# A change to a kernel

A Trainium2 kernel in Tile for eight cores. Each change is traced through the code before it is run; then its result is given, and at the end why.

## The inputs

From the reference program:

~~~python
D_MODEL = 1024
BATCH = 1
SEQ = 256
DEPTH = 2
CHUNK = 64
WINDOW = 128
WIN_CHUNKS = WINDOW // CHUNK
WIN_KEYS = WIN_CHUNKS * CHUNK
ATTN_WIDTH = D_MODEL // 2
POOL_WIDTH = D_MODEL - ATTN_WIDTH
HEAD_DIM = 64
N_Q_HEADS = ATTN_WIDTH // HEAD_DIM
N_KV_HEADS = 2
Q_PER_KV = N_Q_HEADS // N_KV_HEADS
KV_WIDTH = N_KV_HEADS * HEAD_DIM
POOL_WINDOWS = (2, 4, 8, 16)
N_POOL_GROUPS = len(POOL_WINDOWS)
POOL_GROUP_WIDTH = POOL_WIDTH // N_POOL_GROUPS
IN_WIDTH = ATTN_WIDTH + 2 * KV_WIDTH + POOL_WIDTH
D_FF = 2816
N_EXPERTS = 8
TOP_K = 2
N_DENSE = (DEPTH + 1) // 2
N_MOE = DEPTH // 2
RMS_EPS = 1e-6
kernel_name = "hybrid_swa_sink_pool_moe_sandwich"
_drawn_inputs = setup_float32
def setup_float32(seed: int = 0) -> dict:
    key = jax.random.key(0)
    ks = jax.random.split(key, 20)
    f = jnp.float32
    def nrm(k, shape, fan_in):
        return jax.random.normal(k, shape, f) * (fan_in ** -0.5)
    def gain(k, shape):
        return 1.0 + 0.1 * jax.random.normal(k, shape, f)
    return {
        "x": jax.random.normal(ks[0], (BATCH, SEQ, D_MODEL), f),
        "pre_mix_gain": gain(ks[1], (DEPTH, D_MODEL)),
        "w_in": nrm(ks[2], (DEPTH, D_MODEL, IN_WIDTH), D_MODEL),
        "attn_sinks": jax.random.normal(ks[3], (DEPTH, N_Q_HEADS), f),
        "pool_w": nrm(ks[4], (DEPTH, N_POOL_GROUPS, POOL_GROUP_WIDTH, POOL_GROUP_WIDTH), POOL_GROUP_WIDTH),
        "pool_scale": gain(ks[5], (DEPTH, POOL_WIDTH)),
        "attn_out_gain": gain(ks[6], (DEPTH, ATTN_WIDTH)),
        "pool_out_gain": gain(ks[7], (DEPTH, POOL_WIDTH)),
        "w_out": nrm(ks[8], (DEPTH, D_MODEL, D_MODEL), D_MODEL),
        "post_mix_gain": gain(ks[9], (DEPTH, D_MODEL)),
        "pre_ffn_gain": gain(ks[10], (DEPTH, D_MODEL)),
        "post_ffn_gain": gain(ks[11], (DEPTH, D_MODEL)),
        "dense_w_gate": nrm(ks[12], (N_DENSE, D_MODEL, D_FF), D_MODEL),
        "dense_w_up": nrm(ks[13], (N_DENSE, D_MODEL, D_FF), D_MODEL),
        "dense_w_down": nrm(ks[14], (N_DENSE, D_FF, D_MODEL), D_FF),
        "moe_router": nrm(ks[15], (N_MOE, D_MODEL, N_EXPERTS), D_MODEL),
        "moe_w_gate": nrm(ks[16], (N_MOE, N_EXPERTS, D_MODEL, D_FF), D_MODEL),
        "moe_w_up": nrm(ks[17], (N_MOE, N_EXPERTS, D_MODEL, D_FF), D_MODEL),
        "moe_w_down": nrm(ks[18], (N_MOE, N_EXPERTS, D_FF, D_MODEL), D_FF),
    }
def setup_float32(seed=0):
    import zlib
    import numpy as np
    out = dict(_drawn_inputs(seed))
    spreads = {}
    factors = {}
    for name, (base, spread) in spreads.items():
        noise = np.random.default_rng([zlib.crc32(name.encode()), seed]).standard_normal(out[name].shape)
        drawn = base * np.exp(spread * noise) if base else spread * noise
        out[name] = __import__('jax').numpy.asarray(drawn.astype(out[name].dtype))
    for name, factor in factors.items():
        out[name] = (out[name] * factor).astype(out[name].dtype)
    return out
def setup_inputs():
    return {k: jnp.asarray(v).astype(jnp.bfloat16) for k, v in setup_float32(0).items()}
~~~

## The kernel

This version passes the check below.

~~~python
import ml_dtypes
import numpy as np
from concourse import bass, mybir
BF = mybir.dt.bfloat16
F16 = mybir.dt.float16
F32 = mybir.dt.float32
ACT = mybir.ActivationFunctionType
ALU = mybir.AluOpType
AX = mybir.AxisListType
C8 = ("core_a", "core_b", "hbm")
G8 = [list(range(8))]
EPS = 1e-6
CAP = 128
FF = 2816
ASC = 2.0**-6
def input_shard_spec():
    return {
        "pool_w": (None, ("core_a", "core_b"), None, "hbm"),
        "pool_scale": (None, C8),
        "attn_sinks": (None, C8),
        "dense_w_gate": (None, None, C8),
        "dense_w_up": (None, None, C8),
        "dense_w_down": (None, C8, None),
        "moe_w_gate": (None, C8, None, None),
        "moe_w_up": (None, C8, None, None),
        "moe_w_down": (None, C8, None, None),
    }
def _tables():
    p = np.arange(128)
    bias = np.zeros((8, 128, 384), np.float32)
    for h in range(8):
        slope = 2.0 ** -(h + 1)
        for a, off in ((0, 0), (1, 128)):
            nk = 128 if a == 0 else 256
            t = a * 128 + p[:, None]
            s = np.arange(nk)[None, :]
            n = t // 64
            ok = (s // 64 == n) | (s // 64 == n - 1)
            bias[h, :, off : off + nk] = np.where(ok, -slope * np.abs(t - s), -1e30)
    pt = np.zeros((8, 128, 384), np.float32)
    for c in range(8):
        w = (2, 4, 8, 16)[c // 2]
        t = np.arange(256)
        cnt = np.minimum(t + 1, w)
        m = ((t[None, :] - t[:, None] >= 0) & (t[None, :] - t[:, None] < w)) / cnt[None, :]
        m = m - np.eye(256)
        pt[c, :, 0:256] = m[0:128, :]
        pt[c, :, 256:384] = m[128:256, 128:256]
    c16 = np.zeros((128, 128 + 64), np.float32)
    c16[:, 0:128] = np.eye(128)
    for a in range(2):
        for i in range(16):
            c16[p % 16 == i, 128 + a * 32 + a * 16 + i] = 1.0 / ASC
    cb = np.zeros((128, 384), np.float32)
    cb[:, 0:128] = (p[:, None] // 64) == (p[None, :] // 64)
    cb[:, 128:256] = p[:, None] < p[None, :]
    cb[:, 256:384] = 1.0
    c32 = np.zeros((128, 128 + CAP), np.float32)
    c32[:, 0:128] = (p[:, None] % 32) == (p[None, :] % 32)
    c32[:, 128:] = np.arange(CAP)[None, :]
    return (
        bias.astype(ml_dtypes.bfloat16),
        pt.astype(np.float16),
        c16.astype(np.float16),
        cb.astype(ml_dtypes.bfloat16),
        c32,
    )
def kernel(tc, ins, outs):
    nc = tc.nc
    out = outs[0]
    tb_bias, tb_pt, tb_16, tb_b, tb_32 = [nc.inline_tensor(t, name=f"tab{i}") for i, t in enumerate(_tables())]
    pid = nc.sync.partition_id()
    with tc.sbuf_pool(name="sb", bufs=1) as sb, tc.psum_pool(name="ps", bufs=1) as ps:
        def bank(k, name, dt=F32, cols=512):
            return ps.tile([128, cols], dt, name=name, tag=f"b{k}")
        nc.scalar.preload_act_table_set("natural_log_exp_and_others")
        epst = sb.tile([128, 1], F32, name="epst")
        nc.vector.memset(epst[:], EPS)
        x0 = sb.tile([128, 2, 1024], BF, name="x0", tag="big", bufs=5)
        xsrc = ins["x"][0].rearrange("(a p) d -> p a d", p=128)
        nc.sync.dma_start(out=x0[:, 0], in_=xsrc[:, 0])
        nc.scalar.dma_start(out=x0[:, 1], in_=xsrc[:, 1])
        c16 = sb.tile([128, 192], F16, name="c16")
        nc.scalar.dma_start(out=c16[:], in_=tb_16[:, :])
        ident = c16[:, 0:128]
        gp = sb.tile([128, 8], F32, name="gp")
        with nc.allow_non_contiguous_dma(reason="small"):
            nc.gpsimd.dma_start(out=gp[:], in_=ins["pre_mix_gain"][0].rearrange("(k p) -> p k", p=128))
        def load_win(l):
            w = sb.tile([128, 8, 320], BF, name=f"win{l}", tag="win", bufs=2)
            src = ins["w_in"][l].rearrange("(k p) f -> p k f", p=128)
            nc.sync.dma_start(out=w[:, :, 0:64], in_=src[:, :, bass.ds(pid * 64, 64)])
            nc.sync.dma_start(out=w[:, :, 64:128], in_=src[:, :, bass.ds((pid // 4) * 64 + 512, 64)])
            nc.sync.dma_start(out=w[:, :, 128:192], in_=src[:, :, bass.ds((pid // 4) * 64 + 640, 64)])
            nc.sync.dma_start(out=w[:, :, 192:320], in_=src[:, :, bass.ds((pid // 2) * 128 + 768, 128)])
            return w
        def load_wout(l):
            w = sb.tile([128, 8, 1024], BF, name=f"wout{l}", tag="wout")
            nc.sync.dma_start(out=w[0:64], in_=ins["w_out"][l, 0:512].rearrange("(r p) f -> p r f", p=64))
            nc.sync.dma_start(out=w[64:128], in_=ins["w_out"][l, 512:1024].rearrange("(r p) f -> p r f", p=64))
            return w
        win = [load_win(0)]
        c32 = sb.tile([128, 128 + CAP], F32, name="c32")
        nc.scalar.dma_start(out=c32[:], in_=tb_32[:, :])
        cb = sb.tile([128, 384], BF, name="cb")
        nc.scalar.dma_start(out=cb[:], in_=tb_b[:, :])
        bias = sb.tile([128, 384], BF, name="bias")
        nc.sync.dma_start(out=bias[:], in_=tb_bias[bass.ds(pid, 1)].rearrange("o p f -> p (o f)"))
        pt = sb.tile([128, 384], F16, name="pt")
        nc.sync.dma_start(out=pt[:], in_=tb_pt[bass.ds(pid, 1)].rearrange("o p f -> p (o f)"))
        poolw = sb.tile([128, 2, 64], BF, name="poolw")
        psc = sb.tile([128, 2], F32, name="psc")
        snk = sb.tile([128, 2], F32, name="snk")
        yg = sb.tile([128, 2, 8], F32, name="yg")
        with nc.allow_non_contiguous_dma(reason="small"):
            nc.scalar.dma_start(out=poolw[:], in_=ins["pool_w"].rearrange("l o p f -> p l (o f)"))
            nc.gpsimd.dma_start(out=snk[:], in_=ins["attn_sinks"].rearrange("l o -> o l").broadcast_to([128, 2]))
            nc.gpsimd.dma_start(out=psc[64:128], in_=ins["pool_scale"].rearrange("l p -> p l"))
            for l in range(2):
                nc.gpsimd.dma_start(out=yg[0:64, l], in_=ins["attn_out_gain"][l].rearrange("(r p) -> p r", p=64))
                nc.gpsimd.dma_start(out=yg[64:128, l], in_=ins["pool_out_gain"][l].rearrange("(r p) -> p r", p=64))
        wout = [load_wout(0)]
        xo_b = sb.tile([128, 256], BF, name="xo_b")
        for j in range(4):
            nc.sync.dma_start(
                out=xo_b[j * 32 : (j + 1) * 32, :], in_=ins["x"][0, bass.ds(pid * 32, 32), j * 256 : (j + 1) * 256]
            )
        gL = {}
        def load_gain(key, l):
            g = sb.tile([128, 256], BF, name=f"g_{key}{l}")
            for j in range(4):
                nc.scalar.dma_start(
                    out=g[j * 32 : (j + 1) * 32, :],
                    in_=ins[key][l : l + 1, j * 256 : (j + 1) * 256].broadcast_to([32, 256]),
                )
            gL[key, l] = g
        load_gain("post_mix_gain", 0)
        load_gain("pre_ffn_gain", 0)
        load_gain("post_ffn_gain", 0)
        dg = sb.tile([128, 8, 352], BF, name="dg", tag="dgu", bufs=2)
        nc.sync.dma_start(out=dg[:], in_=ins["dense_w_gate"][0].rearrange("(k p) f -> p k f", p=128))
        du = sb.tile([128, 8, 352], BF, name="du", tag="dgu", bufs=2)
        nc.sync.dma_start(out=du[:], in_=ins["dense_w_up"][0].rearrange("(k p) f -> p k f", p=128))
        dd = sb.tile([128, 3, 1024], BF, name="dd", tag="dd")
        nc.sync.dma_start(out=dd[:, 0:2], in_=ins["dense_w_down"][0, 0:256].rearrange("(k p) f -> p k f", p=128))
        nc.sync.dma_start(out=dd[0:96, 2], in_=ins["dense_w_down"][0, 256:352])
        load_gain("pre_mix_gain", 1)
        win.append(load_win(1))
        wout.append(load_wout(1))
        load_gain("post_mix_gain", 1)
        load_gain("pre_ffn_gain", 1)
        load_gain("post_ffn_gain", 1)
        wr = sb.tile([128, 8, 8], BF, name="wr")
        with nc.allow_non_contiguous_dma(reason="small"):
            nc.scalar.dma_start(out=wr[:], in_=ins["moe_router"][0].rearrange("(k p) e -> p k e", p=128))
        CH = [(0, 6), (6, 12), (12, 17), (17, 22)]
        wg = [sb.tile([128, 8, (e - b) * 128], BF, name=f"wg{b}") for b, e in CH]
        wu = [sb.tile([128, 8, (e - b) * 128], BF, name=f"wu{b}") for b, e in CH]
        WD = [(0, 3, "wdp", 1), (3, 2, "dgu", 2), (5, 2, "dgu", 2), (7, 3, "dd", 1), (10, 2, "win", 2), (12, 2, "win", 2), (14, 8, "wout", 1)]
        sg = ins["moe_w_gate"][0, 0].rearrange("(k p) f -> p k f", p=128)
        su = ins["moe_w_up"][0, 0].rearrange("(k p) f -> p k f", p=128)
        sd = ins["moe_w_down"][0, 0].rearrange("(k p) f -> p k f", p=128)
        for c, (b, e) in enumerate(CH):
            f = slice(b * 128, e * 128)
            nc.sync.dma_start(out=wg[c][:, 0:4], in_=sg[:, 0:4, f])
            nc.sync.dma_start(out=wg[c][:, 4:8], in_=sg[:, 4:8, f])
            nc.sync.dma_start(out=wu[c][:, 0:4], in_=su[:, 0:4, f])
            nc.sync.dma_start(out=wu[c][:, 4:8], in_=su[:, 4:8, f])
        wd = {}
        for b, n, tag, nb in WD:
            w = sb.tile([128, n, 1024], BF, name=f"wd{b}", tag=tag, bufs=nb)
            for i in range(n):
                wd[b + i] = w[:, i]
            for i in range(0, n, 2):
                e = min(n, i + 2)
                nc.sync.dma_start(out=w[:, i:e], in_=sd[:, b + i : b + e])
        n_id = [0]
        def t(shape, dt, tag):
            n_id[0] += 1
            return sb.tile(shape, dt, name=f"{tag}_{n_id[0]}", tag=tag)
        def bcast(dst, src, tag, **kw):
            with tc.collective(replica_groups=G8, shared_outs=[dst], sems=1) as cc:
                (r,) = cc.sems
                inc = cc.remote_dma_broadcast_einops(dst, src, remote_sem=r, **kw)
                cc.wait_inc(r, inc, acquire=[dst])
        def inv_sqrt(src, scale, shape, tag):
            ln = t(shape, F32, tag + "_ln")
            nc.scalar.activation(ln[:], src, ACT.Ln, scale=scale, bias=epst[:])
            r = t(shape, F32, tag)
            nc.scalar.activation(r[:], ln[:], ACT.Exp, scale=-0.5)
            return r
        def row_rstd(src):
            sq = t([128, 256], BF, "junk")
            ss = t([128, 1], F32, "ss")
            nc.scalar.activation(sq[:], src, ACT.Square, accum_out=ss[:])
            pss = bank(7, f"pss{n_id[0]}")
            nc.tensor.matmul(pss[:, 0:1], lhsT=c32[:, 0:128], rhs=ss[:], start=True, stop=True)
            return inv_sqrt(pss[:, 0:1], 1.0 / 1024, [128, 1], "rstd")
        def add_normed(x_old, f, key, l, odt=F32):
            r = row_rstd(f)
            rg = t([128, 256], F32, "rg")
            nc.vector.scalar_tensor_tensor(rg[:], f, r[:, 0:1], gL[key, l][:], op0=ALU.mult, op1=ALU.mult)
            xn = t([128, 256], odt, f"x{key}{l}")
            nc.vector.tensor_tensor(xn[:], rg[:], x_old, op=ALU.add)
            return xn
        def normed_h(x, key, l):
            r = row_rstd(x[:])
            h = t([128, 256], F16, f"h{key}{l}")
            nc.vector.scalar_tensor_tensor(h[:], x[:], r[:, 0:1], gL[key, l][:], op0=ALU.mult, op1=ALU.mult)
            return h
        def own_T(h, tag):
            pT = bank(6, f"pT{tag}", F16, 256)
            for c2 in range(2):
                nc.tensor.transpose(pT[:, c2 * 128 : (c2 + 1) * 128], h[:, c2 * 128 : (c2 + 1) * 128], ident)
            hT = t([128, 256], F16, f"hTo{tag}")
            nc.vector.tensor_copy(hT[:], pT[:, 0:256])
            return hT
        def gather_T(hT, tag):
            hA = sb.tile([128, 8, 256], F16, name=f"hA{tag}", tag="big", bufs=5)
            bcast(hA[:], hT[:], tag, repeat="R p f -> S p R f")
            return hA
        def mix(l, rhs, proj_vu, x_old):
            w = win[l]
            pqk = bank(0, f"pqk{l}")
            for k in range(8):
                nc.tensor.matmul(pqk[:, 0:256], lhsT=w[:, k, 0:128], rhs=rhs(k), start=(k == 0), stop=(k == 7))
            pvu = bank(1, f"pvu{l}")
            proj_vu(pvu, w)
            qT = t([64, 256], F16, f"qT{l}")
            kT = t([64, 256], F16, f"kT{l}")
            nc.scalar.activation(qT[:], pqk[0:64, 0:256], ACT.Copy, scale=0.125)
            nc.vector.tensor_copy(kT[:], pqk[64:128, 0:256])
            vu = t([128, 2, 192], F16, f"vu{l}")
            nc.scalar.copy(vu[:, 0], pvu[:, 0:192])
            nc.vector.tensor_copy(vu[:, 1], pvu[:, 192:384])
            ppool = bank(6, f"ppool{l}")
            nc.tensor.matmul(ppool[:, 0:256], lhsT=vu[:, 0, 64:192], rhs=pt[:, 0:256], start=True, stop=False)
            nc.tensor.matmul(ppool[:, 128:256], lhsT=vu[:, 1, 64:192], rhs=pt[:, 256:384], start=False, stop=True)
            y = t([128, 8, 32], F16, f"y{l}")
            prob = []
            for a in range(2):
                nk = 128 * (a + 1)
                s = bank(2 + a, f"s{l}{a}")
                nc.tensor.matmul(s[:, 0:nk], lhsT=ident, rhs=bias[:, a * 128 : a * 128 + nk], start=True, stop=False)
                nc.tensor.matmul(s[:, 0:nk], lhsT=qT[:, a * 128 : (a + 1) * 128], rhs=kT[:, 0:nk], start=False, stop=True)
                m = t([128, 1], F32, f"m{a}")
                nc.vector.reduce_max(m[:], s[:, 0:nk], axis=AX.X)
                nm = t([128, 1], F32, f"nm{a}")
                nc.vector.tensor_scalar(nm[:], m[:], snk[:, l : l + 1], -1.0, op0=ALU.max, op1=ALU.mult)
                e = t([128, 256], F16, f"e{a}")
                sm = t([128, 1], F32, f"sm{a}")
                nc.scalar.activation(e[:, 0:nk], s[:, 0:nk], ACT.Exp, bias=nm[:], accum_out=sm[:])
                es = t([128, 1], F32, f"es{a}")
                nc.scalar.activation(es[:], snk[:, l : l + 1], ACT.Exp, bias=nm[:])
                den = t([128, 1], F32, f"den{a}")
                nc.vector.tensor_tensor(den[:], sm[:], es[:], op=ALU.add)
                ri = t([128, 1], F32, f"ri{a}")
                nc.vector.reciprocal(ri[:], den[:])
                pr = t([128, 256], F16, f"pr{a}")
                nc.vector.tensor_scalar(pr[:, 0:nk], e[:, 0:nk], ri[:, 0:1], None, op0=ALU.mult)
                prob.append(pr)
            pooled = t([128, 256], F16, f"pooled{l}")
            nc.scalar.copy(pooled[:], ppool[:, 0:256])
            pyp = bank(5, f"pyp{l}")
            nc.tensor.matmul(pyp[64:128, 0:256], lhsT=poolw[:, l, :], rhs=pooled[:], start=True, stop=True)
            yv = y[:].rearrange("p s t -> p (s t)")
            nc.vector.tensor_scalar(yv[64:128], pyp[64:128, 0:256], psc[64:128, l : l + 1], None, op0=ALU.mult)
            ppT = bank(4, f"ppT{l}", F16, 384)
            nc.tensor.transpose(ppT[:, 0:128], prob[0][:, 0:128], ident)
            for b in range(2):
                nc.tensor.transpose(ppT[:, 128 + b * 128 : 256 + b * 128], prob[1][:, b * 128 : (b + 1) * 128], ident)
            pT = t([128, 384], F16, f"pT{l}")
            nc.vector.tensor_copy(pT[:, 0:128], ppT[:, 0:128])
            nc.scalar.copy(pT[:, 128:384], ppT[:, 128:384])
            pya = bank(0, f"pya{l}")
            nc.tensor.matmul(pya[0:64, 0:128], lhsT=vu[:, 0, 0:64], rhs=pT[:, 0:128], start=True, stop=True)
            for b in range(2):
                nc.tensor.matmul(
                    pya[0:64, 128:256], lhsT=vu[:, b, 0:64], rhs=pT[:, 128 + b * 128 : 256 + b * 128], start=(b == 0), stop=(b == 1)
                )
            nc.vector.tensor_copy(yv[0:64], pya[0:64, 0:256])
            yr = t([128, 8, 32], F16, f"yr{l}")
            bcast(yr[:], y[:], f"y{l}", rearrange="R p S f -> S p R f")
            sq = t([128, 8, 32], BF, "ysq")
            nc.scalar.activation(sq[:], yr[:], ACT.Square)
            pss = bank(7, f"pyss{l}")
            for r in range(8):
                nc.tensor.matmul(pss[:, 0:32], lhsT=cb[:, 0:128], rhs=sq[:, r, :], start=(r == 0), stop=(r == 7))
            ygd = t([128, 8, 32], F32, "ygd")
            nc.vector.tensor_tensor(ygd[:], yr[:], yg[:, l, :].unsqueeze(2).broadcast_to([128, 8, 32]), op=ALU.mult)
            rs = inv_sqrt(pss[:, 0:32], 1.0 / 512, [128, 32], "yrs")
            yn = t([128, 8, 32], F16, "yn")
            nc.vector.tensor_tensor(yn[:], ygd[:], rs[:].unsqueeze(1).broadcast_to([128, 8, 32]), op=ALU.mult)
            po = bank(1, f"po{l}")
            for r in range(8):
                for j in range(4):
                    nc.tensor.matmul(
                        po[j * 32 : (j + 1) * 32, 0:256],
                        lhsT=yn[:, r, :],
                        rhs=wout[l][:, r, j * 256 : (j + 1) * 256],
                        start=(r == 0),
                        stop=(r == 7),
                        tile_position=(0, j * 32),
                    )
            return add_normed(x_old, po[:, 0:256], "post_mix_gain", l)
        def scatter_sum(part, tag):
            rv = sb.tile([128, 2, 1024], F16, name=f"rv{tag}", tag="big", bufs=5)
            bcast(rv[:], part[:], f"rv{tag}", rearrange="R (S i) a f -> S (R i) a f")
            pf = bank(2, f"pf{tag}")
            for a in range(2):
                for j in range(4):
                    nc.tensor.matmul(
                        pf[j * 32 : (j + 1) * 32, 0:256],
                        lhsT=c16[:, 128 + a * 32 : 160 + a * 32],
                        rhs=rv[:, a, j * 256 : (j + 1) * 256],
                        start=(a == 0),
                        stop=(a == 1),
                        tile_position=(0, j * 32),
                    )
            return pf[:, 0:256]
        ss0 = sb.tile([128, 2], F32, name="ss0")
        h0 = sb.tile([128, 2, 1024], F16, name="h0", tag="big", bufs=5)
        hT0 = sb.tile([128, 8, 256], F16, name="hT0", tag="big", bufs=5)
        nc.scalar.activation(h0[:, 0], x0[:, 0], ACT.Square, accum_out=ss0[:, 0:1])
        nc.vector.scalar_tensor_tensor(
            h0[:, 1], x0[:, 1], 1.0, x0[:, 1], op0=ALU.mult, op1=ALU.mult, accum_out=ss0[:, 1:2]
        )
        rs0 = inv_sqrt(ss0[:], 1.0 / 1024, [128, 2], "rs0")
        hh0 = sb.tile([128, 2, 1024], F16, name="hh0", tag="big", bufs=5)
        for a in range(2):
            nc.vector.tensor_scalar(hh0[:, a], x0[:, a], rs0[:, a : a + 1], None, op0=ALU.mult)
        pt0 = [bank(a, f"pt0{a}", F16, 1024) for a in range(2)]
        for a in range(2):
            for k in range(8):
                nc.tensor.transpose(pt0[a][:, k * 128 : (k + 1) * 128], hh0[:, a, k * 128 : (k + 1) * 128], ident)
                if k % 2:
                    nc.vector.tensor_scalar(
                        hT0[:, k, a * 128 : (a + 1) * 128], pt0[a][:, k * 128 : (k + 1) * 128], gp[:, k : k + 1], None, op0=ALU.mult
                    )
                else:
                    nc.scalar.activation(
                        hT0[:, k, a * 128 : (a + 1) * 128], pt0[a][:, k * 128 : (k + 1) * 128], ACT.Copy, scale=gp[:, k : k + 1]
                    )
        def proj_vu0(pvu, w):
            for a in range(2):
                for k in range(8):
                    nc.tensor.matmul(
                        pvu[:, a * 192 : (a + 1) * 192],
                        lhsT=hT0[:, k, a * 128 : (a + 1) * 128],
                        rhs=w[:, k, 128:320],
                        start=(k == 0),
                        stop=(k == 7),
                    )
        x1 = mix(0, lambda k: hT0[:, k, :], proj_vu0, xo_b[:])
        hF = gather_T(own_T(normed_h(x1, "pre_ffn_gain", 0), "f0"), "f0")
        def nat(hA, k):
            j, c2 = k // 2, k % 2
            return hA[:, :, c2 * 128 + j * 32 : c2 * 128 + (j + 1) * 32]
        nc.scalar.preload_act_table_set("silu_and_others")
        actT = sb.tile([128, 3, 256], F16, name="dact")
        for m in range(3):
            n = 128 if m < 2 else 96
            pgu = bank(3 + m, f"pgu{m}")
            for wi, ww in enumerate((dg, du)):
                for k in range(8):
                    nc.tensor.matmul(
                        pgu[0:n, wi * 256 : (wi + 1) * 256],
                        lhsT=ww[:, k, m * 128 : m * 128 + n],
                        rhs=nat(hF, k),
                        start=(k == 0),
                        stop=(k == 7),
                    )
            th = t([128, 256], F32, "th")
            nc.scalar.activation(th[0:n], pgu[0:n, 0:256], ACT.Silu)
            for a in range(2):
                nc.vector.scalar_tensor_tensor(
                    actT[0:n, m, a * 128 : (a + 1) * 128].rearrange("p (r i) -> p r i", r=8),
                    th[0:n].rearrange("p (r b i) -> p b r i", r=8, b=2)[:, a],
                    ASC,
                    pgu[0:n, 256:512].rearrange("p (r b i) -> p b r i", r=8, b=2)[:, a],
                    op0=ALU.mult,
                    op1=ALU.mult,
                )
        nc.scalar.preload_act_table_set("natural_log_exp_and_others")
        part0 = sb.tile([128, 2, 1024], F16, name="part0", tag="big", bufs=5)
        for a in range(2):
            for hf in range(2):
                pd = bank((0, 1, 6, 7)[a * 2 + hf], f"pd{a}{hf}")
                for m in range(3):
                    n = 128 if m < 2 else 96
                    nc.tensor.matmul(
                        pd[:],
                        lhsT=actT[0:n, m, a * 128 : (a + 1) * 128],
                        rhs=dd[0:n, m, hf * 512 : (hf + 1) * 512],
                        start=(m == 0),
                        stop=(m == 2),
                    )
                if hf:
                    nc.scalar.copy(part0[:, a, hf * 512 : (hf + 1) * 512], pd[:])
                else:
                    nc.vector.tensor_copy(part0[:, a, hf * 512 : (hf + 1) * 512], pd[:])
        x2 = add_normed(x1[:], scatter_sum(part0, "0"), "post_ffn_gain", 0)
        hM = gather_T(own_T(normed_h(x2, "pre_mix_gain", 1), "m1"), "m1")
        def proj_vu1(pvu, w):
            for a in range(2):
                for k in range(8):
                    o = (k % 2) * 128 + (k // 2) * 32
                    for r in range(4):
                        nc.tensor.matmul(
                            pvu[r * 32 : (r + 1) * 32, a * 192 : (a + 1) * 192],
                            lhsT=hM[:, a * 4 + r, o : o + 32],
                            rhs=w[:, k, 128:320],
                            start=(k == 0),
                            stop=(k == 7),
                            tile_position=(0, r * 32),
                        )
        x3 = mix(1, lambda k: nat(hM, k), proj_vu1, x2[:])
        h = normed_h(x3, "pre_ffn_gain", 1)
        hTo = own_T(h, "e")
        hall = sb.tile([128, 2, 1024], F16, name="hall", tag="big", bufs=5)
        with tc.collective(replica_groups=G8, shared_outs=[hall[:]], sems=1) as cc:
            (r,) = cc.sems
            inc = 0
            for j in range(4):
                inc += cc.remote_dma_broadcast_einops(
                    hall[:, :, j * 256 : (j + 1) * 256],
                    h[j * 32 : (j + 1) * 32, :],
                    remote_sem=r,
                    repeat="R (a i) c -> S (R i) a c",
                    sizes={"a": 2},
                )
            cc.wait_inc(r, inc, acquire=[hall[:]])
        pl = bank(7, "pl")
        for k in range(8):
            j, c2 = k // 2, k % 2
            o = c2 * 128 + j * 32
            nc.tensor.matmul(pl[0:32, 0:8], lhsT=hTo[:, o : o + 32], rhs=wr[:, k, :], start=(k == 0), stop=(k == 7))
        lg = sb.tile([32, 8], F32, name="lg")
        nc.vector.tensor_copy(lg[:], pl[0:32, 0:8])
        mx = sb.tile([32, 8], F32, name="mx")
        nc.vector.max(mx[:], lg[:])
        nmx = sb.tile([32, 1], F32, name="nmx")
        nc.vector.tensor_scalar(nmx[:], mx[:, 0:1], -1.0, None, op0=ALU.mult)
        ex = sb.tile([32, 8], F32, name="ex")
        nc.scalar.activation(ex[:], lg[:], ACT.Exp, bias=nmx[:])
        nc.scalar.preload_act_table_set("silu_and_others")
        gm = sb.tile([32, 8], F32, name="gm")
        dn = sb.tile([32, 1], F32, name="dn")
        nc.vector.scalar_tensor_tensor(gm[:], lg[:], mx[:, 1:2], ex[:], op0=ALU.is_ge, op1=ALU.mult, accum_out=dn[:])
        rdn = sb.tile([32, 1], F32, name="rdn")
        nc.vector.reciprocal(rdn[:], dn[:])
        gt = sb.tile([32, 8], F32, name="gt")
        nc.vector.tensor_scalar(gt[:], gm[:], rdn[:, 0:1], None, op0=ALU.mult)
        ge = sb.tile([128, 2], F32, name="ge")
        bcast(ge[:], gt[:], "ge", rearrange="R (a i) S -> S (R i) a", sizes={"a": 2})
        mk = sb.tile([128, 2], BF, name="mk")
        nc.vector.tensor_scalar(mk[:], ge[:], 0.0, None, op0=ALU.is_gt)
        ppos = bank(7, "ppos")
        nc.tensor.matmul(ppos[:, 0:2], lhsT=cb[:, 128:256], rhs=mk[:], start=True, stop=False)
        nc.tensor.matmul(ppos[:, 1:2], lhsT=cb[:, 256:384], rhs=mk[:, 0:1], start=False, stop=True)
        pos = sb.tile([128, 2], F32, name="pos")
        nc.vector.tensor_copy(pos[:], ppos[:, 0:2])
        sel = sb.tile([128, 2, CAP], F16, name="sel")
        selg = sb.tile([128, 2, CAP], F16, name="selg")
        mk32 = sb.tile([128, 2], F32, name="mk32")
        nc.vector.tensor_copy(mk32[:], mk[:])
        for a in range(2):
            nc.vector.tensor_scalar(
                sel[:, a], c32[:, 128 : 128 + CAP], pos[:, a : a + 1], mk32[:, a : a + 1], op0=ALU.is_equal, op1=ALU.mult
            )
        hg = sb.tile([128, 8, CAP], F16, name="hg")
        for b in range(2):
            pg = bank(b, f"pg{b}")
            for k in range(4):
                for a in range(2):
                    nc.tensor.matmul(
                        pg[:, k * CAP : (k + 1) * CAP],
                        lhsT=hall[:, a, (b * 4 + k) * 128 : (b * 4 + k + 1) * 128],
                        rhs=sel[:, a],
                        start=(a == 0),
                        stop=(a == 1),
                    )
            if b:
                nc.scalar.copy(hg[:, 4:8], pg[:, 0 : 4 * CAP])
            else:
                nc.vector.tensor_copy(hg[:, 0:4], pg[:, 0 : 4 * CAP])
        for a in range(2):
            nc.vector.tensor_scalar(
                selg[:, a], c32[:, 128 : 128 + CAP], pos[:, a : a + 1], ge[:, a : a + 1], op0=ALU.is_equal, op1=ALU.mult
            )
        psT = bank(7, "psT", F16, 256)
        for a in range(2):
            nc.tensor.transpose(psT[0:CAP, a * 128 : (a + 1) * 128], selg[:, a], ident)
        sT = sb.tile([128, 2, 128], F16, name="sT")
        nc.vector.tensor_copy(sT[0:CAP], psT[0:CAP, 0:256])
        act = sb.tile([128, 22, CAP], F16, name="mact")
        py = [bank(4 + hf, f"py{hf}") for hf in range(2)]
        groups = [(0, 4), (4, 4), (8, 4), (12, 4), (16, 4), (20, 2)]
        for gi, (m0, gn) in enumerate(groups):
            pgt = bank(gi % 2, f"pgt{gi}")
            put = bank(2 + gi % 2, f"put{gi}")
            for pp, ww in ((pgt, wg), (put, wu)):
                for q in range(gn):
                    m = m0 + q
                    c = next(i for i, (b, e) in enumerate(CH) if b <= m < e)
                    o = (m - CH[c][0]) * 128
                    for k in range(8):
                        nc.tensor.matmul(
                            pp[:, q * CAP : (q + 1) * CAP], lhsT=ww[c][:, k, o : o + 128], rhs=hg[:, k], start=(k == 0), stop=(k == 7)
                        )
            n = gn * CAP
            th = t([128, 4 * CAP], F32, "mth")
            nc.scalar.activation(th[:, 0:n], pgt[:, 0:n], ACT.Silu)
            nc.vector.scalar_tensor_tensor(
                act[:, m0 : m0 + gn].rearrange("p m c -> p (m c)"), th[:, 0:n], ASC, put[:, 0:n], op0=ALU.mult, op1=ALU.mult
            )
            for q in range(gn):
                m = m0 + q
                for hf in range(2):
                    nc.tensor.matmul(
                        py[hf][0:CAP, :], lhsT=act[:, m], rhs=wd[m][:, hf * 512 : (hf + 1) * 512], start=(m == 0), stop=(m == 21)
                    )
        nc.scalar.preload_act_table_set("natural_log_exp_and_others")
        ye = sb.tile([128, 1024], F16, name="ye")
        nc.vector.tensor_copy(ye[0:CAP, 0:512], py[0][0:CAP, :])
        nc.scalar.copy(ye[0:CAP, 512:1024], py[1][0:CAP, :])
        part1 = sb.tile([128, 2, 1024], F16, name="part1", tag="big", bufs=5)
        for a in range(2):
            for hf in range(2):
                pq = bank(a * 2 + hf, f"pq{a}{hf}")
                nc.tensor.matmul(pq[:], lhsT=sT[0:CAP, a], rhs=ye[0:CAP, hf * 512 : (hf + 1) * 512], start=True, stop=True)
                if hf:
                    nc.scalar.copy(part1[:, a, hf * 512 : (hf + 1) * 512], pq[:])
                else:
                    nc.vector.tensor_copy(part1[:, a, hf * 512 : (hf + 1) * 512], pq[:])
        x4 = add_normed(x3[:], scatter_sum(part1, "1"), "post_ffn_gain", 1, odt=BF)
        ob = sb.tile([128, 2, 1024], BF, name="ob", tag="big", bufs=5)
        with tc.collective(replica_groups=G8, shared_outs=[ob[:]], sems=1) as cc:
            (r,) = cc.sems
            inc = 0
            for j in range(4):
                inc += cc.remote_dma_broadcast_einops(
                    ob[:, :, j * 256 : (j + 1) * 256],
                    x4[j * 32 : (j + 1) * 32, :],
                    remote_sem=r,
                    repeat="R (a i) c -> S (R i) a c",
                    sizes={"a": 2},
                )
            cc.wait_inc(r, inc, acquire=[ob[:]])
        ov = out[0].rearrange("(r a i) d -> a r i d", r=8, a=2)
        nc.sync.dma_start(out=ov[0], in_=ob[:, 0])
        nc.scalar.dma_start(out=ov[1], in_=ob[:, 1])
~~~

## The check

Each version is built for the chip and then run in the instruction-level simulator with its race detector on. The run must end, and the outputs must be finite and agree with the reference within bounds. A version can fail by a data race, a semaphore race, a deadlock, NaN or inf, wrong values, a read of memory that it has not written, or a refusal by the build. The simulator fills memory that was never written with NaN and refuses most reads of bytes that still belong to an earlier tile. Tile gives a tile its slot at its first write; tiles of one tag take their slots in the order in which the code first writes them, while other ready work may be reordered; a deadlock over slots is found when the kernel is built.

## Change 1, to the kernel above

~~~diff
--- before.py
+++ after.py
@@ -70,12 +70,16 @@
     out = outs[0]
     tb_bias, tb_pt, tb_16, tb_b, tb_32 = [nc.inline_tensor(t, name=f"tab{i}") for i, t in enumerate(_tables())]
     pid = nc.sync.partition_id()
-    with tc.sbuf_pool(name="sb", bufs=1) as sb, tc.psum_pool(name="ps", bufs=1) as ps:
+    with tc.sbuf_pool(name="sb", bufs=1) as sb, tc.psum_pool(name="ps", bufs=1) as ps, tc.manual_schedule():
         def bank(k, name, dt=F32, cols=512):
             return ps.tile([128, cols], dt, name=name, tag=f"b{k}")
         nc.scalar.preload_act_table_set("natural_log_exp_and_others")
         epst = sb.tile([128, 1], F32, name="epst")
         nc.vector.memset(epst[:], EPS)
+        def after(dma, ins):
+            tc.add_manual_dep(
+                dma.ins, ins.ins.name, mybir.DependencyInfo(mybir.DependencyClass.Sync, mybir.DependencyReason.DATA), reason="pacing"
+            )
         x0 = sb.tile([128, 2, 1024], BF, name="x0", tag="big", bufs=5)
         xsrc = ins["x"][0].rearrange("(a p) d -> p a d", p=128)
         nc.sync.dma_start(out=x0[:, 0], in_=xsrc[:, 0])
@@ -89,91 +93,98 @@
         def load_win(l):
             w = sb.tile([128, 8, 320], BF, name=f"win{l}", tag="win", bufs=2)
             src = ins["w_in"][l].rearrange("(k p) f -> p k f", p=128)
-            nc.sync.dma_start(out=w[:, :, 0:64], in_=src[:, :, bass.ds(pid * 64, 64)])
+            d = nc.sync.dma_start(out=w[:, :, 0:64], in_=src[:, :, bass.ds(pid * 64, 64)])
             nc.sync.dma_start(out=w[:, :, 64:128], in_=src[:, :, bass.ds((pid // 4) * 64 + 512, 64)])
             nc.sync.dma_start(out=w[:, :, 128:192], in_=src[:, :, bass.ds((pid // 4) * 64 + 640, 64)])
             nc.sync.dma_start(out=w[:, :, 192:320], in_=src[:, :, bass.ds((pid // 2) * 128 + 768, 128)])
-            return w
+            win.append(w)
+            return d
         def load_wout(l):
             w = sb.tile([128, 8, 1024], BF, name=f"wout{l}", tag="wout")
-            nc.sync.dma_start(out=w[0:64], in_=ins["w_out"][l, 0:512].rearrange("(r p) f -> p r f", p=64))
-            nc.sync.dma_start(out=w[64:128], in_=ins["w_out"][l, 512:1024].rearrange("(r p) f -> p r f", p=64))
-            return w
-        win = [load_win(0)]
-        c32 = sb.tile([128, 128 + CAP], F32, name="c32")
-        nc.scalar.dma_start(out=c32[:], in_=tb_32[:, :])
-        cb = sb.tile([128, 384], BF, name="cb")
-        nc.scalar.dma_start(out=cb[:], in_=tb_b[:, :])
+            wout.append(w)
+            src = ins["w_out"][l].rearrange("(b r p) f -> b p r f", b=2, p=64)
+            return [
+                nc.sync.dma_start(out=w[b * 64 : (b + 1) * 64, q * 2 : q * 2 + 2], in_=src[b, :, q * 2 : q * 2 + 2])
+                for q in range(4)
+                for b in range(2)
+            ][0]
+        win, wout = [], []
+        load_win(0)
         bias = sb.tile([128, 384], BF, name="bias")
         nc.sync.dma_start(out=bias[:], in_=tb_bias[bass.ds(pid, 1)].rearrange("o p f -> p (o f)"))
         pt = sb.tile([128, 384], F16, name="pt")
         nc.sync.dma_start(out=pt[:], in_=tb_pt[bass.ds(pid, 1)].rearrange("o p f -> p (o f)"))
+        xo_b = sb.tile([128, 256], BF, name="xo_b")
+        nc.sync.dma_start(out=xo_b[:], in_=ins["x"][0, bass.ds(pid * 32, 32)].rearrange("t (j c) -> j t c", j=4))
+        c32 = sb.tile([128, 128 + CAP], F32, name="c32")
+        cb = sb.tile([128, 384], BF, name="cb")
         poolw = sb.tile([128, 2, 64], BF, name="poolw")
         psc = sb.tile([128, 2], F32, name="psc")
         snk = sb.tile([128, 2], F32, name="snk")
         yg = sb.tile([128, 2, 8], F32, name="yg")
+        wr = sb.tile([128, 8, 8], BF, name="wr")
+        gL = {}
         with nc.allow_non_contiguous_dma(reason="small"):
-            nc.scalar.dma_start(out=poolw[:], in_=ins["pool_w"].rearrange("l o p f -> p l (o f)"))
             nc.gpsimd.dma_start(out=snk[:], in_=ins["attn_sinks"].rearrange("l o -> o l").broadcast_to([128, 2]))
             nc.gpsimd.dma_start(out=psc[64:128], in_=ins["pool_scale"].rearrange("l p -> p l"))
+            nc.sync.dma_start(out=poolw[:], in_=ins["pool_w"].rearrange("l o p f -> p l (o f)"))
             for l in range(2):
                 nc.gpsimd.dma_start(out=yg[0:64, l], in_=ins["attn_out_gain"][l].rearrange("(r p) -> p r", p=64))
                 nc.gpsimd.dma_start(out=yg[64:128, l], in_=ins["pool_out_gain"][l].rearrange("(r p) -> p r", p=64))
-        wout = [load_wout(0)]
-        xo_b = sb.tile([128, 256], BF, name="xo_b")
-        for j in range(4):
-            nc.sync.dma_start(
-                out=xo_b[j * 32 : (j + 1) * 32, :], in_=ins["x"][0, bass.ds(pid * 32, 32), j * 256 : (j + 1) * 256]
-            )
-        gL = {}
-        def load_gain(key, l):
-            g = sb.tile([128, 256], BF, name=f"g_{key}{l}")
-            for j in range(4):
-                nc.scalar.dma_start(
-                    out=g[j * 32 : (j + 1) * 32, :],
-                    in_=ins[key][l : l + 1, j * 256 : (j + 1) * 256].broadcast_to([32, 256]),
+            nc.sync.dma_start(out=cb[:], in_=tb_b[:, :])
+            nc.sync.dma_start(out=c32[:], in_=tb_32[:, :])
+            for key, l in (
+                ("post_mix_gain", 0),
+                ("pre_ffn_gain", 0),
+                ("post_ffn_gain", 0),
+                ("pre_mix_gain", 1),
+                ("post_mix_gain", 1),
+                ("pre_ffn_gain", 1),
+                ("post_ffn_gain", 1),
+            ):
+                g = sb.tile([128, 256], BF, name=f"g_{key}{l}")
+                nc.gpsimd.dma_start(
+                    out=g[:], in_=ins[key][l].rearrange("(j c) -> j c", j=4).unsqueeze(1).broadcast_to([4, 32, 256])
                 )
-            gL[key, l] = g
-        load_gain("post_mix_gain", 0)
-        load_gain("pre_ffn_gain", 0)
-        load_gain("post_ffn_gain", 0)
+                gL[key, l] = g
+            nc.gpsimd.dma_start(out=wr[:], in_=ins["moe_router"][0].rearrange("(k p) e -> p k e", p=128))
+        load_wout(0)
         dg = sb.tile([128, 8, 352], BF, name="dg", tag="dgu", bufs=2)
-        nc.sync.dma_start(out=dg[:], in_=ins["dense_w_gate"][0].rearrange("(k p) f -> p k f", p=128))
         du = sb.tile([128, 8, 352], BF, name="du", tag="dgu", bufs=2)
-        nc.sync.dma_start(out=du[:], in_=ins["dense_w_up"][0].rearrange("(k p) f -> p k f", p=128))
         dd = sb.tile([128, 3, 1024], BF, name="dd", tag="dd")
-        nc.sync.dma_start(out=dd[:, 0:2], in_=ins["dense_w_down"][0, 0:256].rearrange("(k p) f -> p k f", p=128))
-        nc.sync.dma_start(out=dd[0:96, 2], in_=ins["dense_w_down"][0, 256:352])
-        load_gain("pre_mix_gain", 1)
-        win.append(load_win(1))
-        wout.append(load_wout(1))
-        load_gain("post_mix_gain", 1)
-        load_gain("pre_ffn_gain", 1)
-        load_gain("post_ffn_gain", 1)
-        wr = sb.tile([128, 8, 8], BF, name="wr")
-        with nc.allow_non_contiguous_dma(reason="small"):
-            nc.scalar.dma_start(out=wr[:], in_=ins["moe_router"][0].rearrange("(k p) e -> p k e", p=128))
+        def load_dense(ins_after):
+            d = nc.sync.dma_start(out=dg[:], in_=ins["dense_w_gate"][0].rearrange("(k p) f -> p k f", p=128))
+            after(d, ins_after)
+            nc.sync.dma_start(out=du[:], in_=ins["dense_w_up"][0].rearrange("(k p) f -> p k f", p=128))
+            nc.sync.dma_start(out=dd[:, 0:2], in_=ins["dense_w_down"][0, 0:256].rearrange("(k p) f -> p k f", p=128))
+            nc.sync.dma_start(out=dd[0:96, 2], in_=ins["dense_w_down"][0, 256:352])
         CH = [(0, 6), (6, 12), (12, 17), (17, 22)]
         wg = [sb.tile([128, 8, (e - b) * 128], BF, name=f"wg{b}") for b, e in CH]
         wu = [sb.tile([128, 8, (e - b) * 128], BF, name=f"wu{b}") for b, e in CH]
         WD = [(0, 3, "wdp", 1), (3, 2, "dgu", 2), (5, 2, "dgu", 2), (7, 3, "dd", 1), (10, 2, "win", 2), (12, 2, "win", 2), (14, 8, "wout", 1)]
-        sg = ins["moe_w_gate"][0, 0].rearrange("(k p) f -> p k f", p=128)
-        su = ins["moe_w_up"][0, 0].rearrange("(k p) f -> p k f", p=128)
-        sd = ins["moe_w_down"][0, 0].rearrange("(k p) f -> p k f", p=128)
-        for c, (b, e) in enumerate(CH):
-            f = slice(b * 128, e * 128)
-            nc.sync.dma_start(out=wg[c][:, 0:4], in_=sg[:, 0:4, f])
-            nc.sync.dma_start(out=wg[c][:, 4:8], in_=sg[:, 4:8, f])
-            nc.sync.dma_start(out=wu[c][:, 0:4], in_=su[:, 0:4, f])
-            nc.sync.dma_start(out=wu[c][:, 4:8], in_=su[:, 4:8, f])
         wd = {}
-        for b, n, tag, nb in WD:
-            w = sb.tile([128, n, 1024], BF, name=f"wd{b}", tag=tag, bufs=nb)
+        def moe_pieces():
+            sg = ins["moe_w_gate"][0, 0].rearrange("(k p) f -> p k f", p=128)
+            su = ins["moe_w_up"][0, 0].rearrange("(k p) f -> p k f", p=128)
+            sd = ins["moe_w_down"][0, 0].rearrange("(k p) f -> p k f", p=128)
+            for c, (b, e) in enumerate(CH):
+                f = slice(b * 128, e * 128)
+                for w, src in ((wg, sg), (wu, su)):
+                    for k in range(0, 8, 2):
+                        yield nc.sync.dma_start(out=w[c][:, k : k + 2], in_=src[:, k : k + 2, f])
+            for b, n, tag, nb in WD:
+                w = sb.tile([128, n, 1024], BF, name=f"wd{b}", tag=tag, bufs=nb)
+                for i in range(n):
+                    wd[b + i] = w[:, i]
+                for i in range(0, n, 2):
+                    e = min(n, i + 2)
+                    yield nc.sync.dma_start(out=w[:, i:e], in_=sd[:, b + i : b + e])
+        pieces = moe_pieces()
+        def prefetch(n, ins_after):
             for i in range(n):
-                wd[b + i] = w[:, i]
-            for i in range(0, n, 2):
-                e = min(n, i + 2)
-                nc.sync.dma_start(out=w[:, i:e], in_=sd[:, b + i : b + e])
+                d = next(pieces, None)
+                if d is not None and i == 0 and ins_after is not None:
+                    after(d, ins_after)
         n_id = [0]
         def t(shape, dt, tag):
             n_id[0] += 1
@@ -223,7 +234,9 @@
             w = win[l]
             pqk = bank(0, f"pqk{l}")
             for k in range(8):
-                nc.tensor.matmul(pqk[:, 0:256], lhsT=w[:, k, 0:128], rhs=rhs(k), start=(k == 0), stop=(k == 7))
+                mm = nc.tensor.matmul(pqk[:, 0:256], lhsT=w[:, k, 0:128], rhs=rhs(k), start=(k == 0), stop=(k == 7))
+                if l == 1 and k == 0:
+                    prefetch(7, mm)
             pvu = bank(1, f"pvu{l}")
             proj_vu(pvu, w)
             qT = t([64, 256], F16, f"qT{l}")
@@ -282,7 +295,11 @@
             yr = t([128, 8, 32], F16, f"yr{l}")
             bcast(yr[:], y[:], f"y{l}", rearrange="R p S f -> S p R f")
             sq = t([128, 8, 32], BF, "ysq")
-            nc.scalar.activation(sq[:], yr[:], ACT.Square)
+            ms = nc.scalar.activation(sq[:], yr[:], ACT.Square)
+            if l == 0:
+                load_dense(ms)
+            else:
+                prefetch(5, ms)
             pss = bank(7, f"pyss{l}")
             for r in range(8):
                 nc.tensor.matmul(pss[:, 0:32], lhsT=cb[:, 0:128], rhs=sq[:, r, :], start=(r == 0), stop=(r == 7))
@@ -309,7 +326,7 @@
             pf = bank(2, f"pf{tag}")
             for a in range(2):
                 for j in range(4):
-                    nc.tensor.matmul(
+                    mm = nc.tensor.matmul(
                         pf[j * 32 : (j + 1) * 32, 0:256],
                         lhsT=c16[:, 128 + a * 32 : 160 + a * 32],
                         rhs=rv[:, a, j * 256 : (j + 1) * 256],
@@ -317,6 +334,8 @@
                         stop=(a == 1),
                         tile_position=(0, j * 32),
                     )
+                    if tag == "0" and a == 0 and j == 0:
+                        prefetch(5, mm)
             return pf[:, 0:256]
         ss0 = sb.tile([128, 2], F32, name="ss0")
         h0 = sb.tile([128, 2, 1024], F16, name="h0", tag="big", bufs=5)
@@ -363,13 +382,16 @@
             pgu = bank(3 + m, f"pgu{m}")
             for wi, ww in enumerate((dg, du)):
                 for k in range(8):
-                    nc.tensor.matmul(
+                    mm = nc.tensor.matmul(
                         pgu[0:n, wi * 256 : (wi + 1) * 256],
                         lhsT=ww[:, k, m * 128 : m * 128 + n],
                         rhs=nat(hF, k),
                         start=(k == 0),
                         stop=(k == 7),
                     )
+                    if m == 0 and wi == 0 and k == 0:
+                        after(load_win(1), mm)
+                        load_wout(1)
             th = t([128, 256], F32, "th")
             nc.scalar.activation(th[0:n], pgu[0:n, 0:256], ACT.Silu)
             for a in range(2):
@@ -381,7 +403,6 @@
                     op0=ALU.mult,
                     op1=ALU.mult,
                 )
-        nc.scalar.preload_act_table_set("natural_log_exp_and_others")
         part0 = sb.tile([128, 2, 1024], F16, name="part0", tag="big", bufs=5)
         for a in range(2):
             for hf in range(2):
@@ -399,6 +420,7 @@
                     nc.scalar.copy(part0[:, a, hf * 512 : (hf + 1) * 512], pd[:])
                 else:
                     nc.vector.tensor_copy(part0[:, a, hf * 512 : (hf + 1) * 512], pd[:])
+        nc.scalar.preload_act_table_set("natural_log_exp_and_others")
         x2 = add_normed(x1[:], scatter_sum(part0, "0"), "post_ffn_gain", 0)
         hM = gather_T(own_T(normed_h(x2, "pre_mix_gain", 1), "m1"), "m1")
         def proj_vu1(pvu, w):
@@ -463,11 +485,11 @@
         sel = sb.tile([128, 2, CAP], F16, name="sel")
         selg = sb.tile([128, 2, CAP], F16, name="selg")
         mk32 = sb.tile([128, 2], F32, name="mk32")
-        nc.vector.tensor_copy(mk32[:], mk[:])
         for a in range(2):
             nc.vector.tensor_scalar(
                 sel[:, a], c32[:, 128 : 128 + CAP], pos[:, a : a + 1], mk32[:, a : a + 1], op0=ALU.is_equal, op1=ALU.mult
             )
+        prefetch(100, nc.vector.tensor_copy(mk32[:], mk[:]))
         hg = sb.tile([128, 8, CAP], F16, name="hg")
         for b in range(2):
             pg = bank(b, f"pg{b}")
@@ -514,13 +536,11 @@
             nc.vector.scalar_tensor_tensor(
                 act[:, m0 : m0 + gn].rearrange("p m c -> p (m c)"), th[:, 0:n], ASC, put[:, 0:n], op0=ALU.mult, op1=ALU.mult
             )
-            for q in range(gn):
-                m = m0 + q
-                for hf in range(2):
-                    nc.tensor.matmul(
-                        py[hf][0:CAP, :], lhsT=act[:, m], rhs=wd[m][:, hf * 512 : (hf + 1) * 512], start=(m == 0), stop=(m == 21)
-                    )
-        nc.scalar.preload_act_table_set("natural_log_exp_and_others")
+        for m in range(22):
+            for hf in range(2):
+                nc.tensor.matmul(
+                    py[hf][0:CAP, :], lhsT=act[:, m], rhs=wd[m][:, hf * 512 : (hf + 1) * 512], start=(m == 0), stop=(m == 21)
+                )
         ye = sb.tile([128, 1024], F16, name="ye")
         nc.vector.tensor_copy(ye[0:CAP, 0:512], py[0][0:CAP, :])
         nc.scalar.copy(ye[0:CAP, 512:1024], py[1][0:CAP, :])
@@ -533,6 +553,7 @@
                     nc.scalar.copy(part1[:, a, hf * 512 : (hf + 1) * 512], pq[:])
                 else:
                     nc.vector.tensor_copy(part1[:, a, hf * 512 : (hf + 1) * 512], pq[:])
+        nc.scalar.preload_act_table_set("natural_log_exp_and_others")
         x4 = add_normed(x3[:], scatter_sum(part1, "1"), "post_ffn_gain", 1, odt=BF)
         ob = sb.tile([128, 2, 1024], BF, name="ob", tag="big", bufs=5)
         with tc.collective(replica_groups=G8, shared_outs=[ob[:]], sems=1) as cc:
~~~

### Trace

1. Hunks in diff order, without judgement.
- `tc.manual_schedule()` is entered, and `after` adds a Sync edge between a DMA and an instruction.
- `load_win` appends to `win` and returns its first DMA. `load_wout` appends to `wout` and splits into eight DMAs of `[64, 2, 1024]`.
- `c32`, `cb`, `poolw`, `wr`, `xo_b` and the gains move to other queues; `xo_b` and each gain become one DMA.
- `load_dense` defers `dg`, `du` (tag `dgu`) and `dd`. `moe_pieces`/`prefetch` defer `wg`, `wu` and `wd`.
- `mix`: `prefetch(7, mm)` for l=1, then `load_dense(ms)` or `prefetch(5, ms)`.
- `scatter_sum`: `prefetch(5, mm)` for tag "0". Dense loop: `after(load_win(1), mm)` and `load_wout(1)`.
- Two table preloads move below the copies.
- The copy into `mk32` moves from above the `sel` loop to below it, inside `prefetch(100, ...)`.
- The `py` matmuls (banks 4 and 5) leave the group loop for their own loop over m = 0..21.

2. `win` and `wout`: does each index exist at its first read? `load_win(0)` runs at the top and fills `win[0]`; `load_wout(0)` fills `wout[0]`. `mix(0)` reads those two. `load_win(1)` and `load_wout(1)` run at m=0, wi=0, k=0 of the dense loop, before `mix(1)`. Tag `wout` has one slot, and the last reader of `wout0` is the `po{0}` group, traced before the dense loop. The eight DMAs cover q=0..3, b=0..1, which is r pairs 0-1, 2-3, 4-5, 6-7 on both 64-partition halves. The source `"(b r p) f -> b p r f"` gives row b*512 + r*64 + p, matching the earlier two DMAs.

3. `load_dense(ms)`: are `dg`, `du` and `dd` written before they are read? It is called in `mix(0)`, and the first read is `lhsT=ww[:, k, ...]` in the dense loop, after `mix(0)` returns. `dd[0:96, 2]` is read only as `dd[0:n, m, ...]` with n = 96 for m=2. Closed by `load_dense(ms)` under `if l == 0`.

4. Piece counts. Gate and up: 4 chunks x 2 tensors x 4 k-pairs = 32. Down: n = 3, 2, 2, 3, 2, 2, 8 gives 2+1+1+2+1+1+4 = 12. The total is 44. The prefetches take 5 (`scatter_sum` "0"), 7 (`mix(1)` first matmul) and 5 (`ms` in `mix(1)`), which makes 17, all in `wg`/`wu`. `prefetch(100, ...)` drains the remaining 27, so `wd[0]` to `wd[21]` all exist before the expert loop. The generator ends at `next(pieces, None)` giving None.

5. Could the down tiles wait on slots that nobody frees? `wd3` and `wd5` take `dgu` after the dense loop's reads; `wd7` takes `dd` after the `pd` matmuls; `wd10` and `wd12` take `win` after `proj_vu1`; `wd14` takes `wout` after `po1`. All those readers precede `prefetch(100)` in the code. A slot wait therefore points backwards, and no cycle appears. The sync queue holds only later loads behind these, up to the output DMA `ov[0]`. Which engine carries the broadcast DMAs is not printed.

6. Pacing edge direction: `dma.ins, ins.ins.name` is passed for an edge whose intended meaning is that the DMA waits for the instruction. Each call names an instruction already traced, so with that meaning the edge points backwards. The other meaning cannot be settled from the printed lines.

7. `xo_b`: partition j*32+t receives x[pid*32+t, j*256:(j+1)*256], the old layout. The gain source repeats each quarter over 32 rows with a zero step; a broadcast source is allowed for a DMA. The destination is `[128, 256]` and the source `[4, 32, 256]`: element counts agree (32768), in the same order. Whether the builder accepts differing ranks is not printed.

8. Table preloads. The part0 and part1 `nc.scalar.copy` calls now run before the log/exp set returns. The Trainium skill's ScalarE page says copy is filler in every set. `row_rstd`'s Ln follows the moved preload in both places. `ex` uses Exp before the silu preload. These hold.

9. `py` loop: m=0 has start, m=21 has stop, and banks 4 and 5 each hold one group. All of `act` is written by six groups (4+4+4+4+4+2 = 22 columns) before m=0. Banks 0 to 3 remain with `pgt`/`put`. No other matmul opens in banks 4 or 5 meanwhile.

10. `mk32`: who writes it before its first read? After the change the order is `mk32 = sb.tile([128, 2], F32, name="mk32")`, then for a=0 and a=1 `nc.vector.tensor_scalar(sel[:, a], ..., mk32[:, a : a + 1], op0=ALU.is_equal, op1=ALU.mult)`, and only then `prefetch(100, nc.vector.tensor_copy(mk32[:], mk[:]))`. Python evaluates the copy as an argument, at that line, so it is traced third. Dependencies follow trace order: the `sel` reads have no earlier writer of `mk32`, and the copy becomes a write after a read. Scheduling is manual and both are on VectorE, so nothing lifts the copy above the loop.

11. Could another line have filled those bytes? The name and default tag `mk32` occur once, with bufs=1, and the tile is created once; no earlier tile of that tag leaves values. The pool gives a slot at first write, which here lies after both reads. So the per-partition scalar is 8 bytes per partition that no instruction has written: both columns, on all 128 partitions, on every core. If the read were let through, NaN times 0 or 1 would fill `sel`, then `hg` through the `pg` matmuls, then the output. `selg` uses `ge`, which is written, so it does not mask the damage.

12. Weighing: the prefetch order, slots, tables and accumulation close. The read of `mk32` ahead of its only write is certain on every schedule and is met before any NaN could reach an output. A builder refusal of the slotless read would be a second form of the same fault. The forecast is a read of memory never written.

Verdict before the run: it reads memory that it has not written, or goes out of bounds (chance of passing: 3 in 100).

### Result

The version read memory that it had not written, or went out of bounds.

~~~text
concourse.bass_interp.WorkerFailure: Worker process crashed during simulation: 1 (exit code 1), 2 (exit code 1), 4 (exit code 1), 5 (exit code 1), 7 (exit code 1), 8 (exit code 1)
Worker 1 raised RuntimeError: Attempt to read data for sbuf tensor mk32_845 (id: 162) accessed memory that's uninitialized
(The other workers' errors are in this exception's `raised`, and on stderr.)
~~~

## Trying a fix

Step 10 found this fault: `mk32_845` in worker 1's message is its `mk32`, read by the `sel` loop before its only write. The other workers' errors are not printed. The repair supplies the copy before the loop, still as the anchor of `prefetch(100, ...)`.

~~~diff
--- before.py
+++ after.py
@@ -486,9 +486,9 @@
         selg = sb.tile([128, 2, CAP], F16, name="selg")
         mk32 = sb.tile([128, 2], F32, name="mk32")
+        prefetch(100, nc.vector.tensor_copy(mk32[:], mk[:]))
         for a in range(2):
             nc.vector.tensor_scalar(
                 sel[:, a], c32[:, 128 : 128 + CAP], pos[:, a : a + 1], mk32[:, a : a + 1], op0=ALU.is_equal, op1=ALU.mult
             )
-        prefetch(100, nc.vector.tensor_copy(mk32[:], mk[:]))
         hg = sb.tile([128, 8, CAP], F16, name="hg")
         for b in range(2):
~~~

The copy now writes both columns of `mk32` on all 128 partitions before the two `sel` instructions read them. The 27 remaining loads are traced two vector instructions earlier, but the last readers of the slots they reuse still come before them, so no slot wait turns forward. No space is added. The remaining risk is a fault later in the kernel that the crash hid, such as in the expert loop. Chance of passing: 91 in 100.

The patched version passed the check.

The run confirms that writing `mk32` above the two `sel` reads closes the fault, and no further fault showed in the simulator; the patched version was not run on a chip. This is a cure. It adds no wait beyond the copy's own data dependencies, keeps every prefetch of the change, and keeps the copy as the pacing instruction. One edit was made and the run tested it.

## Why change 1 failed

The deciding rule comes from the code and the check's rule on unwritten memory: dependencies follow the order in which instructions are written, so a later write cannot feed an earlier read. Before the change the copy stood directly above the `sel` loop, and that position was the only protection.

A chip would be harmed too (not run). By the code, `sel` would be multiplied by whatever bytes lay there instead of the 0/1 mask, so wrong token rows could reach `hg`.

The trace in hindsight. Step 10 decided it, and step 11 closed the other sources of those bytes. The recounts hold: 32 + 12 = 44 pieces, 5 + 7 + 5 = 17 taken, 27 left; six groups give 22 columns; 128 x 256 = 32768 elements.

Step 1 is false on one point: `xo_b` does not move to another queue. It was loaded by `nc.sync.dma_start` before the change and still is; its four DMAs became one. Nothing later rests on that.

Steps 5, 6 and 7 left doubts on the broadcasts' engine, the edge direction and differing ranks. The patched version has the same lines and passed the build and the simulator. That settles that they are accepted and give no deadlock; it does not by itself show which way the pacing edges point or which engine carries the broadcasts. Step 12's alternative, a refusal by the builder, is settled by the message: the read failed during simulation, after the build.

To carry over. When a change moves a write of a tile, for instance into a call's argument to serve as a pacing instruction, check that the write still stands above every read that needs its value.
